# A change to a kernel

A Trainium2 kernel in raw Bass. Each change is traced through the code before it is run; then its result is given, and at the end why.

## The inputs

From the reference program:

~~~python
D_MODEL = 1024
BATCH = 1
SEQ = 512
DEPTH = 1
ROPE_THETA = 500000.0
NORM_EPS = 1e-6
BLOCK_Q = 128
MLA_HEADS = 8
MLA_NOPE_DIM = 64
MLA_ROPE_DIM = 32
MLA_QK_DIM = MLA_NOPE_DIM + MLA_ROPE_DIM
MLA_V_DIM = 64
MLA_Q_RANK = 384
MLA_KV_RANK = 256
MLA_WIDTH = MLA_HEADS * MLA_V_DIM
DIFF_HEADS = 4
DIFF_HEAD_DIM = 64
DIFF_V_DIM = 2 * DIFF_HEAD_DIM
DIFF_ROT_DIM = DIFF_HEAD_DIM // 4
DIFF_QK_WIDTH = DIFF_HEADS * 2 * DIFF_HEAD_DIM
DIFF_WIDTH = DIFF_HEADS * DIFF_V_DIM
N_BRANCHES = 2
IN_SIZES = (MLA_Q_RANK, MLA_KV_RANK, MLA_ROPE_DIM, DIFF_QK_WIDTH, DIFF_QK_WIDTH, DIFF_WIDTH, N_BRANCHES * D_MODEL)
IN_WIDTH = MLA_Q_RANK + MLA_KV_RANK + MLA_ROPE_DIM + 2 * DIFF_QK_WIDTH + DIFF_WIDTH + N_BRANCHES * D_MODEL
FFN_HIDDEN = ((-(-8 * D_MODEL // 3) + 255) // 256) * 256
CHUNK = 64
EPS = 1e-6
ATT_HEADS = 16
ATT_KV_HEADS = 2
HEAD_DIM = 64
ATT_GROUP = ATT_HEADS // ATT_KV_HEADS
ATT_WIDTH = ATT_HEADS * HEAD_DIM
KV_WIDTH = ATT_KV_HEADS * HEAD_DIM
def setup_inputs(seed=0):
    out = dict(first_inputs(seed))
    for name, value in second_inputs(seed + 1).items():
        if name != "x":
            out[name + "_2"] = value
    return out
def setup_inputs(seed=0):
    import zlib
    import numpy as np
    out = dict(_drawn_inputs(seed))
    spreads = {}
    factors = {'norm_mix_g': 3.063,
     'b_gate': 3.195,
     'mla_q_norm_g': 8.0,
     'mla_kv_norm_g': 8.0,
     'diff_lambda_k1': 8.0,
     'diff_lambda_q2': 8.0,
     'diff_subln_g': 6.647,
     'norm_ffn_g': 3.972,
     'norm_final_g': 2.842,
     'norm_g_2': 3.021,
     'b_merge_2': 24.562,
     'att_sinks_2': 64.0,
     'sg_b_2': 2.905,
     'sg_ln_g_2': 8.0,
     'sg_ln_b_2': 29.666}
    for name, (base, spread) in spreads.items():
        noise = np.random.default_rng([zlib.crc32(name.encode()), seed]).standard_normal(out[name].shape)
        drawn = base * np.exp(spread * noise) if base else spread * noise
        out[name] = __import__('jax').numpy.asarray(drawn.astype(out[name].dtype))
    for name, factor in factors.items():
        out[name] = (out[name] * factor).astype(out[name].dtype)
    return out
~~~

## The kernel

This version passes the check below. Parts that the changes do not touch are left out, as marked.

~~~python
import math
from contextlib import ExitStack
import concourse.bass as bass
from concourse import mybir
ALU = mybir.AluOpType
ACT = mybir.ActivationFunctionType
AX = mybir.AxisListType
F32 = mybir.dt.float32
F32R = mybir.dt.float32r
I32 = mybir.dt.int32
P = 128
S = 512
TT = S // P
D = 1024
KD = D // P
# ... lines 16 to 18 left out
MH, MN, MR, MV = 8, 64, 32, 64
MQ = MN + MR
QR, KVR = 384, 256
LAT = QR + KVR + MR
DH, DD, DV = 4, 64, 128
# ... lines 24 to 26 left out
AH, AG, AD = 16, 2, 64
# ... lines 28 to 30 left out
ROW0 = {}
# ... lines 32 to 39 stand in the diff
_u = 0
for _n, _c in COUNTS:
    U0[_n] = _u
# ... lines 43 to 48 left out
for _n, _c in COUNTS:
    for _i in range(_c):
# ... lines 51 to 57 left out
        elif _at == _per - 1:
            for _b in range(4):
                FULL[_g + _b // 2, _b % 2] = ("first", _first + _b + 1) if _b < 3 else ("used", len(GROUP))
            _first, _g = _first + 3, _g + 2
def group_of(u):
# ... lines 63 to 93 stand in the diff
    return 2 * (g - sum(a < g for a in ACT_FREED)) + m + 1
# ... lines 95 to 101 left out
def build(nc, A):
    with ExitStack() as ctx:
        def sem(name):
            return ctx.enter_context(nc.semaphore(name))
        def sems(names):
            return [sem(n) for n in names.split()]
        def keep(name, shape, dt=F32):
            return ctx.enter_context(nc.sbuf_tensor(name, shape, dt))
        def overlay(*tensors):
            with ExitStack() as sub:
                return [sub.enter_context(nc.sbuf_tensor(n, s, d)) for n, s, d in tensors]
# ... lines 113 to 123 left out
        assert NROWS <= 64
# ... lines 125 to 156 stand in the diff
        with ExitStack() as b2:
            def b2keep(name, shape, dt=F32):
                return b2.enter_context(nc.sbuf_tensor(name, shape, dt))
            def b2share(*tensors):
                with ExitStack() as sub:
                    return [sub.enter_context(nc.sbuf_tensor(n, s, d)) for n, s, d in tensors]
# ... lines 163 to 177 left out
        ps_s = ctx.enter_context(nc.psum_tensor("ps_s", [P, 2, S], F32))
        ps_t = ctx.enter_context(nc.psum_tensor("ps_t", [P, S], F32))
# ... lines 180 to 200 left out
        first_bank_full, bank_free, bank_free_act = sems("first_bank_full bank_free bank_free_act")
# ... lines 202 to 208 left out
        dve_chain, act_chain, pool_chain = sems("dve_chain act_chain pool_chain")
        (norm_squared, rstd_made, norm_scaled, norm_scaled_act, norm_turned, norm_hi, norm_lo) = sems(
            "norm_squared rstd_made norm_scaled norm_scaled_act norm_turned norm_hi norm_lo")
        angle_ready, sincos_made, lam_summed, lam_exp = sems("angle_ready sincos_made lam_summed lam_exp")
# ... lines 213 to 218 stand in the diff
         diff_rinv_made) = sems(
            "diff_s_full diff_max_made diff_exp_made diff_p_ready diff_t_full diff_pt_made diff_pv_done "
            "diff_rinv_made")
        (o_copied, o_squared, diff_rstd_made, o_scaled, o_turned, od_hi_made, od_made) = sems(
            "o_copied o_squared diff_rstd_made o_scaled o_turned od_hi_made od_made")
        merged, merged_hi, merged_lo, h_hi_made, h_lo_made = sems("merged merged_hi merged_lo h_hi_made h_lo_made")
# ... lines 225 to 241 left out
        wbm, wbd, wout = chunks(A["w_branch_mla"]), chunks(A["w_branch_diff"]), chunks(A["w_out"])
# ... lines 243 to 246 left out
        def unit_source(u):
# ... lines 248 to 260 left out
            if name in ("out", "wo"):
# ... lines 262 to 268 stand in the diff
            if name == "qn":
# ... lines 270 to 274 left out
            if name == "mv":
                return ukv[:, :, :, MN:MN + MV], 2, 512
# ... lines 277 to 284 stand in the diff
                m = {"att": wao, "sgo": wso}[name]
                return m[:, :, c0:c0 + w], 8, w
# ... lines 287 to 291 left out
        def _(sp):
# ... lines 293 to 300 left out
            def straight(u):
                if u >= 2:
                    sp.wait_ge(w_lo_made, u - 1)
                load(u, u % 2, *unit_source(u))
# ... lines 305 to 356 left out
                sp.dma_start(ov[:, t, :], res[:, t, :]).then_inc(out_written, 16)
# ... lines 358 to 364 stand in the diff
            pool.memset(ident[:, :], 1.0).then_inc(pool_chain, 1)
            pool.memset(tmp[:, 0, 0:P], 0.0).then_inc(pool_chain, 1)
            pool.memset(tmp[:, 1, :], 0.0).then_inc(pool_chain, 1)
# ... lines 368 to 380 left out
            G = nc.gpsimd
            linked = [4]
            def linked_after(ins):
# ... lines 384 to 389 stand in the diff
                linked_after(G.tensor_scalar(v, diff_ssq, 1.0 / DV, EPS, ALU.mult, ALU.add))
                if hd:
                    pool.wait_ge(o_scaled, TT * hd)
# ... lines 393 to 404 left out
        def _(act):
            def hi(u):
                s = u % 2
                src, k, w = unit_source(u)
                act.wait_ge(w_landed[s], landed_count(u))
                if u >= 2:
                    act.wait_ge(w_used, u - 1)
                nc.scalar.activation(w_hi[:, s, 0:k * w], stage[:, s, 0:k * w], ACT.Copy).then_inc(w_hi_made, 1)
            def bank(u, b):
                g, m = group_of(u) + b // 2, b % 2
                by, count = FULL[g, m]
                if by == "first":
                    act.wait_ge(first_bank_full, count)
                else:
                    act.wait_ge(w_used, count)
                return ps_mm[:, 2 * (g % 2) + m, :]
            def hi_half(u, h):
                s = u % 2
                src, k, w = unit_source(u)
                act.wait_ge(w_landed[s], landed_count(u))
                if u >= 2:
                    act.wait_ge(w_used, u - 1)
                n = k * w // 2
                ins = nc.scalar.activation(w_hi[:, s, h * n:(h + 1) * n], stage[:, s, h * n:(h + 1) * n], ACT.Copy)
                if h:
                    ins.then_inc(w_hi_made, 1)
            def squares(src, out, acc, signal):
                nc.scalar.activation(out, src, ACT.Square, accum_out=acc).then_inc(signal, 1)
            def norm_hi_chunk(row, base, k):
                act.wait_ge(norm_turned, base + k + 1)
                nc.scalar.activation(act_hi[:, k, :], side_bank(k), ACT.Copy,
                                     scale=col[:, ROW0[row] + k:ROW0[row] + k + 1]).then_inc(norm_hi, 1)
            def norm_hi_chunks(row, base):
# ... lines 438 to 445 stand in the diff
                                         ).then_inc(signal, 1)
# ... lines 447 to 479 left out
            act.wait_ge(bank_free, freed(2, 1))
            for t in range(TT):
                squares(lat[:, t, 0:QR], tmp[:, 0, 0:QR], ssq[:, t:t + 1], lat_squared)
# ... lines 483 to 510 stand in the diff
                    dst, i, scale = (qm, v - U0["qn"], MQ ** -0.5) if v < U0["qp"] else (km, v - U0["kn"], 1.0)
                    for m in range(2):
                        nc.scalar.activation(dst[0:MN, 4 * i + 2 * m + 1, :], bank(v, m)[MN:P, :],
                                             ACT.Copy, scale=scale).then_inc(nope_kept, 1)
                if v == U0["kn"] + 1 or v == U0["mv"]:
# ... lines 516 to 523 stand in the diff
                    nc.scalar.activation(om_hi[rr, h // 2, :], ps_o[rr, :], ACT.Copy).then_inc(o_hi_made, 1)
                if LAG <= p < NP + LAG:
# ... lines 526 to 540 left out
                                         accum_out=rsum[:, p % 4:p % 4 + 1]).then_inc(exp_made, 1)
# ... lines 542 to 554 stand in the diff
                if 0 <= hd < DH and r == 0:
                    act.wait_ge(diff_pv_done, 4 * hd + 4)
                    act.wait_ge(diff_rinv_made, hd + 1)
                    if hd:
                        act.wait_ge(o_turned, hd)
                    for t in range(TT):
                        c = 4 * (hd % 2) + t
                        nc.scalar.activation(o_sb[:, t * P:(t + 1) * P], ps_o[:, t * P:(t + 1) * P], ACT.Copy,
# ... lines 563 to 569 stand in the diff
                    q = p - LAG
# ... lines 571 to 587 left out
                if 0 <= hd < DH and r == 0:
# ... lines 589 to 596 stand in the diff
                if c >= 0:
                    act.wait_ge(merged, c + 1)
                    nc.scalar.activation(act_hi[:, c, :], gates[:, c, :], ACT.Copy, scale=0.5).then_inc(merged_hi, 1)
# ... lines 600 to 663 left out
            def z_bank(u, m):
                if u > U0["zs"]:
                    act.wait_ge(bank_free, freed(u - 1, m))
                nc.scalar.activation(tmp[:, m, :], bank(u, m), ACT.Tanh, scale=0.5
                                     ).then_inc(z_tanh, 1)
# ... lines 669 to 679 left out
            for p in range(WIN_STEPS + 1):
# ... lines 681 to 702 left out
                                             ).then_inc(win_exp_made, 1)
# ... lines 704 to 714 stand in the diff
                for m in range(2):
                    c = 2 * i + m
                    act.wait_ge(bank_free, freed(u - 1, m))
# ... lines 718 to 773 left out
        def _(dve):
# ... lines 775 to 782 left out
            def lo(u):
                s = u % 2
                src, k, w = unit_source(u)
                dve.wait_ge(w_hi_made, u + 1)
                V.tensor_tensor(w_lo[:, s, 0:k * w], stage[:, s, 0:k * w], w_hi[:, s, 0:k * w].bitcast(F32),
                                ALU.subtract).then_inc(w_lo_made, 1)
            def lo_half(u, h):
                s = u % 2
                src, k, w = unit_source(u)
                dve.wait_ge(w_hi_made, u + 1)
                n = k * w // 2
                ins = V.tensor_tensor(w_lo[:, s, h * n:(h + 1) * n], stage[:, s, h * n:(h + 1) * n],
                                      w_hi[:, s, h * n:(h + 1) * n].bitcast(F32), ALU.subtract)
                if h:
                    ins.then_inc(w_lo_made, 1)
            def bank(u, b):
                g, m = group_of(u) + b // 2, b % 2
                by, count = FULL[g, m]
                if by == "first":
                    dve.wait_ge(first_bank_full, count)
                else:
                    dve.wait_ge(w_used, count)
                return ps_mm[:, 2 * (g % 2) + m, :]
            def rsqrt_of(n, made=None, c0=0):
# ... lines 807 to 809 left out
                for step in range(3):
                    after(link(V.tensor_tensor(t, y, y, ALU.mult)))
                    after(link(V.scalar_tensor_tensor(out=t, in0=t, scalar=-0.5, in1=v, op0=ALU.mult, op1=ALU.mult)))
                    ins = V.scalar_tensor_tensor(out=y, in0=t, scalar=1.5, in1=y, op0=ALU.add, op1=ALU.mult)
# ... lines 814 to 863 left out
            for k in range(KD):
                dve.wait_ge(norm_hi, k + 1)
                if k < 4:
                    cc = slice(512 * k, 512 * k + 512)
                    ins = V.tensor_tensor(w_lo[:, 0, cc], stage[:, 0, cc], w_hi[:, 0, cc].bitcast(F32), ALU.subtract)
# ... lines 869 to 923 left out
            for t in range(TT):
                V.tensor_scalar(lat[:, t, 0:QR], lat[:, t, 0:QR], rstd[:, t:t + 1], None, ALU.mult
# ... lines 926 to 932 stand in the diff
                V.scalar_tensor_tensor(out=lt_lo[:, i, :], in0=side_bank(i), scalar=col[:, row:row + 1],
                                       in1=lt_hi[:, i, :].bitcast(F32), op0=ALU.mult, op1=ALU.subtract
# ... lines 935 to 941 stand in the diff
            t = tmp[rr, 1, :]
            after(link(V.stream_shuffle(t, src, swap16)))
            after(link(V.tensor_tensor(t, t, rope_m[rr, 1, :], ALU.mult)))
            after(link(V.tensor_tensor(tmp[rr, 0, :], src, rope_m[rr, 0, :], ALU.mult)))
# ... lines 946 to 952 stand in the diff
                t = tmp[:, m, :]
                c0 = link(V.stream_shuffle(t, src, swap))
                V.scalar_tensor_tensor(out=dst, in0=src, scalar=scale, in1=tab[:, 0, :], op0=ALU.mult, op1=ALU.mult
                                       ).then_inc(bank_free, 1)
                after(c0)
                after(link(V.scalar_tensor_tensor(out=t, in0=t, scalar=scale, in1=tab[:, 1, :], op0=ALU.mult,
                                                  op1=ALU.mult)))
                dve.wait_ge(bank_free, freed(u, m))
                if signal is not None:
                    V.tensor_tensor(dst, dst, t, ALU.add).then_inc(signal, 1)
                    dve.wait_ge(signal, count)
                else:
                    after(link(V.tensor_tensor(dst, dst, t, ALU.add)))
            for u in range(U0["qn"], U0["mv"]):
                if u != U0["kn"]:
                    lo(u + 1)
                for m in range(2):
# ... lines 970 to 975 left out
                    if u < U0["qp"]:
                        i = u - U0["qn"]
                        dve.wait_ge(nope_kept, 2 * i + m + 1)
                        V.tensor_scalar(qm[0:MN, 4 * i + 2 * m, :], src[0:MN, :], MQ ** -0.5, None, ALU.mult
                                        ).then_inc(bank_free, 1)
                    else:
                        i = u - U0["kn"]
                        dve.wait_ge(nope_kept, 4 + 2 * i + m + 1)
# ... lines 984 to 989 stand in the diff
                    n = P * (p % 4 + 1)
                    b = p % 4
                    dve.wait_ge(s_full, p + 1)
# ... lines 993 to 1002 left out
                if 1 <= p <= NP:
# ... lines 1004 to 1008 left out
# ... lines 1009 to 1040 stand in the diff
                    for e in range(2):
# ... lines 1042 to 1061 left out
                if 0 <= hd < DH and r == 2:
                    dve.wait_ge(diff_rstd_made, hd + 1)
# ... lines 1064 to 1079 stand in the diff
                                           ).then_inc(merged_lo, 1)
# ... lines 1081 to 1159 left out
            def z_bank(u, m, c, n):
                dve.wait_ge(z_tanh, n + 1)
                V.scalar_tensor_tensor(out=gu[:, c, :], in0=tmp[:, m, :], scalar=1.0, in1=bank(u, m), op0=ALU.add,
                                       op1=ALU.mult).then_inc(bank_free, 1)
# ... lines 1164 to 1188 left out
            for p in range(WIN_STEPS + 2):
# ... lines 1190 to 1221 left out
                if p >= LAG + 1 and (p - LAG - 1) % 4 == 3 and p - LAG - 1 < NP:
                    g8 = (p - LAG - 1) // 4
                    dve.wait_ge(win_pv_done, 4 * g8 + 4)
# ... lines 1225 to 1235 stand in the diff
                for m in range(2):
# ... lines 1237 to 1319 left out
        def _(pe):
# ... lines 1321 to 1392 left out
            acts_x = (act_hi, act_lo)
            def straight(u, kind, acts, a=0, b=None, chunk_waits=None, w_by_chunk=False):
                src, k, w = unit_source(u)
                g = group_of(u)
# ... lines 1397 to 1408 stand in the diff
                             start=True, stop=True)
# ... lines 1410 to 1430 left out
            turn_chunks(x_sc, 1, 0)
# ... lines 1432 to 1439 stand in the diff
                    pe.wait_ge(lat_lo, i - 3)
                for t in range(TT):
                    if i < 5:
                        ins = T.transpose(side_bank(i)[:, t * P:(t + 1) * P], lat[:, t, i * P:(i + 1) * P], ident[:, :])
# ... lines 1444 to 1451 stand in the diff
            for i in range(3):
                straight(U0["qn"] + i, "F", lat_q)
# ... lines 1454 to 1459 left out
            for p in range(MLA_STEPS):
# ... lines 1461 to 1472 left out
                if q >= 0:
# ... lines 1474 to 1476 left out
                        pe.wait_ge(pt_made, q)
# ... lines 1478 to 1484 stand in the diff
                        pe.wait_ge(bank_free, freed(U0["mv"], 3))
# ... lines 1486 to 1488 left out
                    rr = slice((h % 2) * MV, (h % 2) * MV + MV)
                    for j in range(t + 1):
# ... lines 1491 to 1500 stand in the diff
            NP = 4 * DH
            for p in range(DIFF_STEPS):
                if p < NP:
                    h, t = p // 4, p % 4
                    n = P * (t + 1)
# ... lines 1506 to 1513 stand in the diff
                if 0 <= q < NP:
# ... lines 1515 to 1518 left out
                    if q >= 7 and (q - 7) % 4 == 0:
                        pe.wait_ge(od_made, (q - 7) // 4 + 1)
# ... lines 1521 to 1527 stand in the diff
                    if t == 0 and h:
# ... lines 1529 to 1533 left out
                if q >= 6 and (q - 6) % 4 == 0:
                    hd = (q - 6) // 4
                    pe.wait_ge(o_scaled, 4 * hd + 4)
                    pe.wait_ge(diff_pt_made, min(q + 1, NP))
                    for t in range(TT):
# ... lines 1539 to 1545 stand in the diff
            turn_chunks(n_sc, 2, KD)
            uf = U0["ffn"]
            gf = group_of(uf)
            for h in range(2):
                unit(uf + h, (uf + h) % 2, (gf + h) % 2, lambda m: bank_due(gf + h, m), "F", 8, 256, acts_x,
                     chunk_waits=(norm_lo, KD) if h == 0 else None)
# ... lines 1552 to 1585 left out
            for p in range(WIN_STEPS):
# ... lines 1587 to 1605 left out
                if 0 <= q < NP:
# ... lines 1607 to 1613 left out
                    for e in range(2):
                        for kb in range(0 if q // 8 else 1, 2):
# ... lines 1616 to 1622 stand in the diff
                    pe.wait_ge(win_pt_made, min(q + 1, NP))
# ... lines 1624 to 1697 left out
~~~

## The check

Each version is built for the chip and then run in the instruction-level simulator with its race detector on. The run must end, and the outputs must be finite and agree with the reference within bounds. A version can fail by a data race, a semaphore race, a deadlock, NaN or inf, wrong values, a read of memory that it has not written, or a refusal by the build. The simulator fills memory that was never written with NaN and refuses most reads of bytes that still belong to an earlier tile.

## Change 1, to the kernel above

~~~diff
--- before.py
+++ after.py
@@ -32,8 +32,8 @@
 for _n, _c in ROWS:
     ROW0[_n] = sum(c for _, c in ROWS[:len(ROW0)])
 NROWS = sum(c for _, c in ROWS)
-COUNTS = [("lat", 3), ("gate_a", 4), ("qn", 2), ("qp", 1), ("kn", 2), ("mv", 1), ("gate_b", 4), ("dq", 2), ("dk", 2),
-          ("dv", 2), ("mrg_m", 4), ("mrg_d", 4), ("out", 4), ("ffn", 22), ("down", 12),
+COUNTS = [("lat", 3), ("dv", 2), ("qn", 2), ("qp", 1), ("kn", 2), ("mv", 1), ("dk", 2), ("dq", 2),
+          ("gate_m", 8), ("gate_b", 4), ("mrg_d", 4), ("out", 4), ("ffn", 22), ("down", 12),
           ("q2", 4), ("kv2", 1), ("za", 4), ("zs", 4), ("u2", 4), ("vs", 4), ("ga", 4), ("att", 4), ("gs", 4),
           ("sgo", 4), ("wo", 4)]
 U0 = {}
@@ -63,31 +63,39 @@
     return GROUP[u]
 def window_head(i, e):
     return 4 * (i // 2) + i % 2 + 2 * e
-ACT_FREED = ([group_of(U0[n]) + i for n in ("gate_a", "gate_b") for i in range(4)]
+ACT_FREED = ([group_of(U0[n]) + i for n in ("dk", "dq") for i in range(2)]
+             + [group_of(U0["gate_m"]) + 2 * i for i in range(4)]
+             + [group_of(U0["gate_b"]) + i for i in range(4)]
              + [group_of(U0["ffn"]) + 2 * j for j in range(KF // 2)]
              + [group_of(U0[n]) + i for n in ("za", "ga", "gs") for i in range(4)])
 LAG = 3
 class Stream:
-    def __init__(self, name, units, per, weights):
-        self.name, self.per = name, per
-        self.cuts = [units * per * sum(weights[:p]) // sum(weights) for p in range(len(weights) + 1)]
+    def __init__(self, first, per, weights):
+        self.first, self.per = first, per
+        total, begins = sum(per), [sum(per[:i]) for i in range(len(per))]
+        self.cuts = [total * sum(weights[:p]) // sum(weights) for p in range(len(weights) + 1)]
         def step_of(n):
             return next(p for p in range(len(weights)) if self.cuts[p + 1] > n)
+        self.begins = begins
         self.banks = {}
         self.starts = {}
-        for i in range(units):
-            self.starts[step_of(i * per)] = U0[name] + i
+        for i, (n0, n) in enumerate(zip(begins, per)):
+            self.starts.setdefault(step_of(n0), []).append(first + i)
             for m in range(2):
-                self.banks.setdefault(step_of(i * per + (m + 1) * per // 2 - 1) + 1, []).append((i, m))
+                self.banks.setdefault(step_of(n0 + (m + 1) * n // 2 - 1) + 1, []).append((first + i, m))
     def started(self, p):
-        return self.starts.get(p)
+        return self.starts.get(p, ())
+    def pieces(self, p):
+        a, b = self.cuts[p], self.cuts[p + 1]
+        return [(self.first + i, max(a, n0) - n0, min(b, n0 + n) - n0)
+                for i, (n0, n) in enumerate(zip(self.begins, self.per)) if a < b and n0 < b and a < n0 + n]
 MLA_STEPS = 4 * MH + LAG
-MLA_STREAM = Stream("gate_b", 4, 48, [0, 0, 1] + [2] * (MLA_STEPS - 3))
+MLA_STREAM = Stream(U0["dk"], [48] * 4, [0, 0, 1] + [2] * (MLA_STEPS - 3))
 DIFF_STEPS = 4 * DH + LAG + 4
-DIFF_STREAM = Stream("mrg_m", 4, 24, [2] * 4 * DH + [3] * LAG + [4, 4, 4, 0])
+DIFF_STREAM = Stream(U0["gate_m"] + 1, [24, 48, 24, 48, 24, 48, 24], [2] * 4 * DH + [3] * LAG + [4, 4, 4, 0])
 WIN_PIECES = 32
 WIN_STEPS = WIN_PIECES + LAG + 2
-WIN_STREAM = Stream("zs", 4, 48, [1] * WIN_STEPS)
+WIN_STREAM = Stream(U0["zs"], [48] * 4, [1] * WIN_STEPS)
 def act_freed(g, m):
     return 2 * sum(a < g for a in ACT_FREED) + m + 1
 def dve_freed(g, m):
@@ -125,32 +133,24 @@
         small = keep("small", [P, 384])
         rope2 = keep("rope2", [P, 2, S])
         tmp = keep("tmp", [P, 2, S])
-        (rope_m, rope_d, pt) = overlay(("rope_m", [P, 2, S], F32), ("rope_d", [P, 2, S], F32), ("pt", [P, 2, S], F32))
+        (rope_m, rope_d, pt, dq) = overlay(("rope_m", [P, 2, S], F32), ("rope_d", [P, 2, S], F32), ("pt", [P, 2, S], F32),
+                                           ("dq", [P, 2, S], F32))
         (p2, o_sb, o_sq) = overlay(("p2", [P, 2, S], F32), ("o_sb", [P, S], F32), ("o_sq", [P, S], F32))
         res = keep("res", [P, TT, D])
         (x_in, x_sc, rows, lamv, pos_i, pos_i2, pos_f, rt) = overlay(
             ("x_in", [P, TT, D], F32), ("x_sc", [P, TT, D], F32), ("rows", [P, P], F32), ("lamv", [P, 4, DD], F32),
             ("pos_i", [P, S], I32), ("pos_i2", [P, S], I32), ("pos_f", [P, 2, S], F32), ("rt", [P, 4, S], F32))
-        with ExitStack() as b1:
-            def b1keep(name, shape, dt=F32):
-                return b1.enter_context(nc.sbuf_tensor(name, shape, dt))
-            gates = b1keep("gates", [P, 16, S])
-            with ExitStack() as sub:
-                lt_hi = sub.enter_context(nc.sbuf_tensor("lt_hi", [P, 5, S], F32R))
-                lt_lo = sub.enter_context(nc.sbuf_tensor("lt_lo", [P, 5, S], F32R))
-            om_hi = b1keep("om_hi", [P, 4, S], F32R)
-            om_lo = b1keep("om_lo", [P, 4, S], F32R)
-            prob = b1keep("prob", [P, 4, S])
-            with ExitStack() as sub:
-                qm, km, vm = [sub.enter_context(nc.sbuf_tensor(n, s, F32)) for n, s in (
-                    ("qm", [P, MH, S]), ("km", [P, MH, S]), ("vm", [P, TT, MH * MV]))]
-            with ExitStack() as sub:
-                sub.enter_context(nc.sbuf_tensor("pad_lat", [P, MH, S], F32))
-                lat = sub.enter_context(nc.sbuf_tensor("lat", [P, TT, LAT], F32))
-            with ExitStack() as sub:
-                dq, dk, dv = [sub.enter_context(nc.sbuf_tensor(n, [P, TT, S], F32)) for n in ("dq", "dk", "dv")]
-                od_hi = sub.enter_context(nc.sbuf_tensor("od_hi", [P, DH, S], F32R))
-                od_lo = sub.enter_context(nc.sbuf_tensor("od_lo", [P, DH, S], F32R))
+        (qm, km, vm, dk, dv, om_hi, om_lo, prob, qd) = overlay(
+            ("qm", [P, MH, S], F32), ("km", [P, MH, S], F32), ("vm", [P, TT, MH * MV], F32), ("dk", [P, DH, S], F32),
+            ("dv", [P, TT, S], F32), ("om_hi", [P, 4, S], F32R), ("om_lo", [P, 4, S], F32R), ("prob", [P, 4, S], F32),
+            ("qd", [P, 2 * DH, S], F32R))
+        (kd_hi, kd_lo, gates, _, od) = overlay(
+            ("kd_hi", [P, 2 * DH, S], F32R), ("kd_lo", [P, 2 * DH, S], F32R), ("gates", [P, 8, S], F32),
+            ("pad_od", [P, 16, S], F32), ("od", [P, DH, 2, S], F32R))
+        (gates_b,) = overlay(("gates_b", [P, 8, S], F32))
+        (_, lt_hi, lt_lo, _, lat) = overlay(
+            ("pad_lt", [P, 28, S], F32), ("lt_hi", [P, 5, S], F32R), ("lt_lo", [P, 5, S], F32R),
+            ("pad_lat", [P, 2, S], F32), ("lat", [P, TT, LAT], F32))
         (h_hi, h_lo, sl, gf_b) = overlay(("h_hi", [P, KF, S], F32R), ("h_lo", [P, KF, S], F32R),
                                          ("sl", [P, 2, S], F32), ("gf_b", [P, D], F32))
         (n_sc,) = overlay(("n_sc", [P, TT, D], F32))
@@ -213,6 +213,8 @@
         (lat_squared, lat_scaled, lat_turned, lat_hi, lat_lo, kpe_spread) = sems(
             "lat_squared lat_scaled lat_turned lat_hi lat_lo kpe_spread")
         nope_kept, qp_roped, q_spread = sems("nope_kept qp_roped q_spread")
+        d_swapped, d_roped, qd_hi_made, qd_lo_made, kd_hi_made, kd_lo_made = sems(
+            "d_swapped d_roped qd_hi_made qd_lo_made kd_hi_made kd_lo_made")
         (s_full, max_made, exp_made, p_ready, t_full, pt_made, pv_done, o_hi_made, o_free) = sems(
             "s_full max_made exp_made p_ready t_full pt_made pv_done o_hi_made o_free")
         (diff_s_full, diff_max_made, diff_exp_made, diff_p_ready, diff_t_full, diff_pt_made, diff_pv_done,
@@ -262,7 +264,10 @@
                 return wide({"out": wout, "wo": wo2}[name], 512 * (i // 2), i % 2)
             if name == "down":
                 return wide(w_down, 512 * (i // 6), i % 6, DOWN_K)
-            if name == "gate_a":
+            if name == "gate_m":
+                c0 = 256 * (i // 2)
+                if i % 2:
+                    return wbm[:, :, c0:c0 + w], 4, w
                 return w_in[:, :, C_G + c0:C_G + c0 + w], 8, w
             if name == "gate_b":
                 return w_in[:, :, C_G + 1024 + c0:C_G + 1024 + c0 + w], 8, w
@@ -277,8 +282,6 @@
             if name in ("dq", "dk"):
                 b = {"dq": C_DQ, "dk": C_DK}[name]
                 return w_in[:, :, b + c0:b + c0 + w], 8, w
-            if name == "mrg_m":
-                return wbm[:, :, c0:c0 + w], 4, w
             if name == "mrg_d":
                 return wbd[:, :, c0:c0 + w], 4, w
             if name in ("att", "sgo"):
@@ -358,7 +361,7 @@
             sp.wait_ge(out_written, 16 * TT)
         def landed_count(u):
             def dmas(v):
-                return 3 if U0["qn"] <= v < U0["kn"] else 2 if U0["kn"] <= v < U0["gate_b"] else 1
+                return 3 if U0["qn"] <= v < U0["kn"] else 2 if U0["kn"] <= v < U0["dk"] else 1
             return 16 * sum(dmas(v) for v in range(u % 2, u + 1, 2))
         @block.gpsimd
         def _(pool):
@@ -384,6 +387,14 @@
                 linked[0] += 1
                 ins.then_inc(pool_chain, 1)
                 pool.wait_ge(pool_chain, linked[0])
+            for n in range(2 * DH):
+                dst = dk[:, n, :] if n < DH else dq[:, n % 2, :]
+                t = tmp[:, n % 2, :]
+                pool.wait_ge(d_swapped, n + 1)
+                pool.wait_ge(sincos_made, 2)
+                linked_after(G.tensor_tensor(dst, dst, rope_d[:, 0, :], ALU.mult))
+                linked_after(G.tensor_tensor(t, t, rope_d[:, 1, :], ALU.mult))
+                G.tensor_tensor(dst, dst, t, ALU.add).then_inc(d_roped, 1)
             v, y, t = diff_var, diff_rstd, diff_nt
             for hd in range(DH):
                 pool.wait_ge(o_squared, TT * (hd + 1))
@@ -438,8 +449,29 @@
                 for k in range(KD):
                     norm_hi_chunk(row, base, k)
             def gate_bank(u, m, c):
-                nc.scalar.activation(gates[:, c, :], bank(u, m), ACT.Tanh, scale=0.5,
+                nc.scalar.activation((gates, gates_b)[c // 8][:, c % 8, :], bank(u, m), ACT.Tanh, scale=0.5,
                                      bias=hcol[:, ROW0["b_gate"] + c:ROW0["b_gate"] + c + 1]).then_inc(bank_free_act, 1)
+            def diff_bank(u, m):
+                n = 2 * (u - U0["dk"]) + m
+                if n < DH:
+                    nc.scalar.activation(dk[:, n, :], bank(u, m), ACT.Copy).then_inc(bank_free_act, 1)
+                else:
+                    if n >= DH + 2:
+                        act.wait_ge(qd_lo_made, 2 * (n - DH - 1))
+                    nc.scalar.activation(dq[:, n % 2, :], bank(u, m), ACT.Copy, scale=DD ** -0.5
+                                         ).then_inc(bank_free_act, 1)
+            def diff_q_hi(hd):
+                act.wait_ge(d_roped, DH + hd + 1)
+                for e in range(2):
+                    rr = slice(e * DD, e * DD + DD)
+                    nc.scalar.activation(qd[rr, 2 * hd + e, :], dq[rr, hd % 2, :], ACT.Copy).then_inc(qd_hi_made, 1)
+            def diff_k_hi(hd):
+                act.wait_ge(d_roped, hd + 1)
+                act.wait_ge(s_full, 4 * MH)
+                for e in range(2):
+                    for half in range(2):
+                        nc.scalar.activation(kd_hi[half * DD:half * DD + DD, 2 * hd + e, :], dk[e * DD:e * DD + DD, hd, :],
+                                             ACT.Copy).then_inc(kd_hi_made, 1)
             def scale_tiles(out, src, c0=0, signal=norm_scaled_act):
                 for t, n in ((1, D), (3, D // 2)):
                     nc.scalar.activation(out[:, t, 0:n], src[:, t, 0:n], ACT.Copy, scale=rstd[:, c0 + t:c0 + t + 1]
@@ -483,28 +515,18 @@
                 act.wait_ge(lat_squared, 2 * t + 1)
                 squares(lat[:, t, QR:QR + KVR], tmp[:, 0, 0:KVR], ssq[:, 4 + t:5 + t], lat_squared)
                 act.wait_ge(lat_squared, 2 * t + 2)
-            for m in range(2):
-                gate_bank(3, m, m)
             hi(5)
-            for m in range(2):
-                gate_bank(4, m, 2 + m)
             for i in range(5):
                 row = ROW0["mla_q_norm_g"] + i
                 act.wait_ge(lat_turned, i + 1)
                 nc.scalar.activation(lt_hi[:, i, :], side_bank(i), ACT.Copy, scale=col[:, row:row + 1]
                                      ).then_inc(lat_hi, 1)
-            hi(6)
-            for m in range(2):
-                gate_bank(5, m, 4 + m)
-            hi(7)
-            for m in range(2):
-                gate_bank(6, m, 6 + m)
             def spread_q(h):
                 if h % 4 == 0:
                     act.wait_ge(qp_roped, h // 4 + 1)
                 nc.scalar.activation(qm[MN:MQ, h, :], prob[32 * (h % 4):32 * (h % 4) + 32, 2 + h // 4, :],
                                      ACT.Copy).then_inc(q_spread, 1)
-            for u in range(U0["qn"] + 1, U0["gate_b"] + 1):
+            for u in range(U0["qn"] + 1, U0["dk"] + 1):
                 hi(u)
                 v = u - 1
                 if v < U0["qp"] or U0["kn"] <= v < U0["mv"]:
@@ -516,8 +538,8 @@
                     for h in range(2 * (v - U0["kn"]) - 2, 2 * (v - U0["kn"])):
                         spread_q(h)
             NP = 4 * MH
-            for p in range(MLA_STEPS + 1):
-                if p > LAG and (p - LAG - 1) % 4 == 3:
+            for p in range(MLA_STEPS + 3):
+                if p > LAG and (p - LAG - 1) % 4 == 3 and p - LAG - 1 < NP:
                     h = (p - LAG - 1) // 4
                     rr = slice((h % 2) * MV, (h % 2) * MV + MV)
                     act.wait_ge(pv_done, p - LAG)
@@ -542,13 +564,20 @@
                 if p < 2:
                     spread_q(4 + 2 * p)
                     spread_q(5 + 2 * p)
-                for i, m in MLA_STREAM.banks.get(p, ()):
-                    gate_bank(U0["gate_b"] + i, m, 8 + 2 * i + m)
+                for u, m in MLA_STREAM.banks.get(p, ()):
+                    diff_bank(u, m)
+                for u, m in MLA_STREAM.banks.get(p - 2, ()):
+                    if u >= U0["dq"]:
+                        diff_q_hi(2 * (u - U0["dq"]) + m)
+                if NP < p <= NP + DH:
+                    diff_k_hi(p - NP - 1)
                 for h in range(2):
-                    if MLA_STREAM.started(p - 1 - h) is not None:
-                        hi_half(MLA_STREAM.started(p - 1 - h) + 1, h)
-            for u in range(U0["dq"] + 1, U0["mrg_m"] + 1):
-                hi(u)
+                    for u in MLA_STREAM.started(p - 1 - h):
+                        hi_half(u + 1, h)
+                if p == MLA_STEPS + 1:
+                    hi(U0["gate_m"] + 1)
+            for m in range(2):
+                gate_bank(U0["gate_m"], m, m)
             NP = 4 * DH
             for p in range(DIFF_STEPS + 1):
                 hd, r = (p - LAG - 4) // 4, (p - LAG - 4) % 4
@@ -563,7 +592,7 @@
                                              scale=diff_rinv[:, c:c + 1]).then_inc(o_copied, 1)
                 if 0 <= hd < DH and r == 3:
                     act.wait_ge(o_turned, hd + 1)
-                    nc.scalar.activation(od_hi[:, hd, :], ps_t[:, :], ACT.Copy,
+                    nc.scalar.activation(od[:, hd, 0, :], ps_t[:, :], ACT.Copy,
                                          scale=col[:, ROW0["diff_subln_g"]:ROW0["diff_subln_g"] + 1]
                                          ).then_inc(od_hi_made, 1)
                 if LAG <= p < NP + LAG:
@@ -589,8 +618,18 @@
                     for t in range(TT):
                         act.wait_ge(o_copied, 4 * hd + t + 1)
                         squares(o_sb[:, t * P:(t + 1) * P], o_sq[:, t * P:(t + 1) * P], diff_ssq[:, t:t + 1], o_squared)
-                if DIFF_STREAM.started(p - 1) is not None:
-                    hi(DIFF_STREAM.started(p - 1) + 1)
+                for u, m in DIFF_STREAM.banks.get(p, ()):
+                    i = u - U0["gate_m"]
+                    if i % 2 == 0:
+                        if i == 4 and m == 0:
+                            act.wait_ge(kd_lo_made, 4 * DH)
+                        gate_bank(u, m, i + m)
+                for u in DIFF_STREAM.started(p - 1):
+                    hi(u + 1)
+            for i in range(4):
+                hi(U0["gate_b"] + i + 1)
+                for m in range(2):
+                    gate_bank(U0["gate_b"] + i, m, 8 + 2 * i + m)
             for c in range(-1, 8):
                 if c % 2 and c < 7:
                     hi(U0["mrg_d"] + (c + 1) // 2 + 1)
@@ -704,11 +743,11 @@
                 if p >= 1 and (p - 1) % 4 == 3 and p - 1 < NP:
                     act.wait_ge(sink_diff, (p - 1) // 4 + 1)
                     nc.scalar.activation(esink, dsink, ACT.Exp).then_inc(sink_exp, 1)
-                for i, m in WIN_STREAM.banks.get(p, ()):
-                    z_bank(U0["zs"] + i, m)
+                for u, m in WIN_STREAM.banks.get(p, ()):
+                    z_bank(u, m)
                 for h in range(2):
-                    if WIN_STREAM.started(p - 1 - h) is not None:
-                        hi_half(WIN_STREAM.started(p - 1 - h) + 1, h)
+                    for u in WIN_STREAM.started(p - 1 - h):
+                        hi_half(u + 1, h)
             for i in range(4):
                 u = U0["u2"] + i
                 hi(u + 1)
@@ -926,7 +965,7 @@
                                 ).then_inc(lat_scaled, 1)
                 V.tensor_scalar(lat[:, t, QR:QR + KVR], lat[:, t, QR:QR + KVR], rstd[:, 4 + t:5 + t], None, ALU.mult
                                 ).then_inc(lat_scaled, 1)
-            lo(5)
+            lo(U0["qn"])
             for i in range(5):
                 row = ROW0["mla_q_norm_g"] + i
                 dve.wait_ge(lat_hi, i + 1)
@@ -935,7 +974,6 @@
                                        ).then_inc(lat_lo, 1)
             swap16 = [i ^ 16 for i in range(32)]
             swap8 = [i ^ 8 if i < 16 else i for i in range(32)]
-            lo(6)
             dve.wait_ge(lat_turned, 6)
             rr = slice(MN, MQ)
             src = side_bank(5)[MN:MQ, :]
@@ -946,7 +984,9 @@
             after(link(V.tensor_tensor(tmp[rr, 0, :], tmp[rr, 0, :], t, ALU.add)))
             for h in range(MH):
                 V.tensor_copy(km[MN:MQ, h, :], tmp[rr, 0, :]).then_inc(kpe_spread, 1)
-            lo(7)
+            dve.wait_ge(sincos_made, 3)
+            for t in range(TT):
+                V.tensor_copy(dv[:, t, :], bank(U0["dv"] + 1, t)).then_inc(bank_free, 1)
             dve.wait_ge(kpe_spread, MH)
             def rope_bank(u, m, dst, tab, swap, scale=1.0, signal=None, count=None):
                 src = bank(u, m)
@@ -984,6 +1024,19 @@
                         V.tensor_copy(km[0:MN, 4 * i + 2 * m, :], src[0:MN, :]).then_inc(bank_free, 1)
             for t in range(TT):
                 V.tensor_copy(vm[:, t, :], bank(U0["mv"], t)).then_inc(bank_free, 1)
+            def diff_q_lo(hd):
+                for e in range(2):
+                    rr, other = slice(e * DD, e * DD + DD), slice((1 - e) * DD, (1 - e) * DD + DD)
+                    dve.wait_ge(qd_hi_made, 2 * hd + e + 1)
+                    V.tensor_tensor(qd[other, 2 * hd + e, :], dq[rr, hd % 2, :], qd[rr, 2 * hd + e, :].bitcast(F32),
+                                    ALU.subtract).then_inc(qd_lo_made, 1)
+            def diff_k_lo(hd):
+                for e in range(2):
+                    rr = slice(e * DD, e * DD + DD)
+                    for half in range(2):
+                        dve.wait_ge(kd_hi_made, 4 * hd + 2 * e + 2)
+                        V.tensor_tensor(kd_lo[half * DD:half * DD + DD, 2 * hd + e, :], dk[rr, hd, :],
+                                        kd_hi[rr, 2 * hd + e, :].bitcast(F32), ALU.subtract).then_inc(kd_lo_made, 1)
             NP = 4 * MH
             for p in range(MLA_STEPS + 3):
                 if p < NP:
@@ -1009,32 +1062,37 @@
                     V.tensor_scalar(prob[:, b, 0:n], prob[:, b, 0:n], rinv[:, b:b + 1], None, ALU.mult
                                     ).then_inc(p_ready, 1)
                 if p < 2:
-                    lo_half(U0["gate_b"], p)
+                    lo_half(U0["dk"], p)
+                for u, m in MLA_STREAM.banks.get(p, ()):
+                    n = 2 * (u - U0["dk"]) + m
+                    dve.wait_ge(bank_free_act, act_freed(group_of(u), m))
+                    if n >= 2:
+                        dve.wait_ge(d_roped, n - 1)
+                    V.stream_shuffle(tmp[:, n % 2, :], dk[:, n, :] if n < DH else dq[:, n % 2, :], swap8
+                                     ).then_inc(d_swapped, 1)
+                for u, m in MLA_STREAM.banks.get(p - 2, ()):
+                    if u >= U0["dq"]:
+                        diff_q_lo(2 * (u - U0["dq"]) + m)
+                if NP < p <= NP + DH:
+                    diff_k_lo(p - NP - 1)
                 for h in range(2):
-                    if MLA_STREAM.started(p - 3 - h) is not None:
-                        lo_half(MLA_STREAM.started(p - 3 - h) + 1, h)
-            for name, dst in (("dq", dq), ("dk", dk)):
-                for i in range(2):
-                    u = U0[name] + i
-                    lo(u + 1)
-                    for m in range(2):
-                        rope_bank(u, m, dst[:, 2 * i + m, :], rope_d, swap8, DD ** -0.5 if name == "dq" else 1.0)
-            for i in range(2):
-                u = U0["dv"] + i
-                lo(u + 1)
-                for t in range(TT if i else 0):
-                    V.tensor_copy(dv[:, t, :], bank(u, t)).then_inc(bank_free, 1)
-            def gated(u, m, c):
-                V.scalar_tensor_tensor(out=gates[:, c, :], in0=gates[:, c, :], scalar=1.0, in1=bank(u, m),
+                    for u in MLA_STREAM.started(p - 3 - h):
+                        lo_half(u + 1, h)
+                if p == MLA_STEPS + 1:
+                    lo(U0["gate_m"] + 1)
+            def gated(u, m, c, gate_unit):
+                dve.wait_ge(bank_free_act, act_freed(group_of(gate_unit), m))
+                g = (gates, gates_b)[c // 8][:, c % 8, :]
+                V.scalar_tensor_tensor(out=g, in0=g, scalar=1.0, in1=bank(u, m),
                                        op0=ALU.add, op1=ALU.mult).then_inc(bank_free, 1)
             NP = 4 * DH
             for p in range(DIFF_STEPS + 1):
                 hd, r = (p - LAG - 4) // 4, (p - LAG - 4) % 4
                 if 0 <= hd < DH and r == 3:
                     dve.wait_ge(od_hi_made, hd + 1)
-                    V.scalar_tensor_tensor(out=od_lo[:, hd, :], in0=ps_t[:, :],
+                    V.scalar_tensor_tensor(out=od[:, hd, 1, :], in0=ps_t[:, :],
                                            scalar=col[:, ROW0["diff_subln_g"]:ROW0["diff_subln_g"] + 1],
-                                           in1=od_hi[:, hd, :].bitcast(F32), op0=ALU.mult, op1=ALU.subtract
+                                           in1=od[:, hd, 0, :].bitcast(F32), op0=ALU.mult, op1=ALU.subtract
                                            ).then_inc(od_made, 1)
                 if p < NP:
                     n = P * (p % 4 + 1)
@@ -1064,16 +1122,20 @@
                     for t in range(TT):
                         V.tensor_scalar(o_sb[:, t * P:t * P + P], o_sb[:, t * P:t * P + P], diff_rstd[:, t:t + 1], None,
                                         ALU.mult).then_inc(o_scaled, 1)
-                for i, m in DIFF_STREAM.banks.get(p, ()):
-                    gated(U0["mrg_m"] + i, m, 2 * i + m)
-                if DIFF_STREAM.started(p - 2) is not None:
-                    lo(DIFF_STREAM.started(p - 2) + 1)
+                for u, m in DIFF_STREAM.banks.get(p, ()):
+                    i = u - U0["gate_m"]
+                    if i % 2:
+                        gated(u, m, i - 1 + m, u - 1)
+                for u in DIFF_STREAM.started(p - 2):
+                    lo(u + 1)
+            for i in range(4):
+                lo(U0["gate_b"] + i + 1)
             for c in range(-1, 8):
                 if c >= 0:
                     u, m = U0["mrg_d"] + c // 2, c % 2
-                    gated(u, m, 8 + c)
+                    gated(u, m, 8 + c, U0["gate_b"] + c // 2)
                     dve.wait_ge(bank_free, freed(u, m))
-                    V.tensor_tensor(gates[:, c, :], gates[:, c, :], gates[:, 8 + c, :], ALU.add).then_inc(merged, 1)
+                    V.tensor_tensor(gates[:, c, :], gates[:, c, :], gates_b[:, c, :], ALU.add).then_inc(merged, 1)
                     dve.wait_ge(merged_hi, c + 1)
                     V.scalar_tensor_tensor(out=act_lo[:, c, :], in0=gates[:, c, :], scalar=0.5,
                                            in1=act_hi[:, c, :].bitcast(F32), op0=ALU.mult, op1=ALU.subtract
@@ -1225,11 +1287,12 @@
                     V.tensor_tensor(a_tok[:, g8 % 2, :].rearrange("p (h n) -> p h n", h=8),
                                     ps_o[:, :].rearrange("p (h n) -> p h n", h=8),
                                     rden2.unsqueeze(2).broadcast_to([P, 8, AD]), ALU.mult).then_inc(a_kept, 1)
-                for i, m in WIN_STREAM.banks.get(p, ()):
-                    z_bank(U0["zs"] + i, m, 2 * i + m, 2 * i + m)
+                for u, m in WIN_STREAM.banks.get(p, ()):
+                    n = 2 * (u - U0["zs"]) + m
+                    z_bank(u, m, n, n)
                 for h in range(2):
-                    if WIN_STREAM.started(p - 3 - h) is not None:
-                        lo_half(WIN_STREAM.started(p - 3 - h) + 1, h)
+                    for u in WIN_STREAM.started(p - 3 - h):
+                        lo_half(u + 1, h)
             for i in range(4):
                 u = U0["u2"] + i
                 lo(u + 1)
@@ -1397,12 +1460,8 @@
                 unit(u, u % 2, g % 2, lambda m: bank_due(g, m), kind, k, w, acts, a, b,
                      chunk_waits=chunk_waits, w_by_chunk=w_by_chunk)
             def stream(st, p, acts):
-                a, b = st.cuts[p], st.cuts[p + 1]
-                while a < b:
-                    i = a // st.per
-                    e = min(b, (i + 1) * st.per)
-                    straight(U0[st.name] + i, "F", acts, a - i * st.per, e - i * st.per)
-                    a = e
+                for u, a, b in st.pieces(p):
+                    straight(u, "F", acts(u), a, b)
             def keep_warm(n):
                 for _ in range(n):
                     T.matmul(ps_o[:, :], ident_r[:, :], window_r[:, :, :].rearrange("p e n -> p (e n)"),
@@ -1432,8 +1491,7 @@
             wide_unit(0, acts_x, chunk_waits=(norm_lo, 0), w_by_chunk=True)
             wide_unit(1, acts_x, chunk_waits=(norm_lo, 0))
             straight(2, "T", acts_x)
-            straight(3, "F", acts_x)
-            straight(4, "F", acts_x)
+            wide_unit(U0["dv"], acts_x)
             pe.wait_ge(lat_scaled, 2 * TT)
             for i in range(6):
                 if i >= 4:
@@ -1444,8 +1502,7 @@
                     else:
                         ins = T.transpose(side_bank(i)[0:MQ, t * P:(t + 1) * P], lat[:, t, LAT - MQ:LAT], ident[:, :])
                 ins.then_inc(lat_turned, 1)
-            straight(5, "F", acts_x)
-            straight(6, "F", acts_x)
+            wide_unit(U0["dv"] + 1, acts_x)
             lat_q = (lt_hi[:, 0:3, :], lt_lo[:, 0:3, :])
             lat_kv = (lt_hi[:, 3:5, :], lt_lo[:, 3:5, :])
             pe.wait_ge(lat_lo, 5)
@@ -1478,7 +1535,7 @@
                     for j in range(t + 1):
                         ins = T.transpose(ps_t[:, j * P:(j + 1) * P], prob[:, q % 4, j * P:(j + 1) * P], ident[:, :])
                     ins.then_inc(t_full, 1)
-                stream(MLA_STREAM, p, acts_x)
+                stream(MLA_STREAM, p, lambda u: acts_x)
                 if q >= 0:
                     h, t = q // 4, q % 4
                     if q == 0:
@@ -1491,10 +1548,7 @@
                         ins = T.matmul(ps_o[rr, t * P:(t + 1) * P], vm[:, j, h * MV:(h + 1) * MV],
                                        pt[:, q % 2, j * P:(j + 1) * P], start=(j == 0), stop=(j == t))
                     ins.then_inc(pv_done, 1)
-            for i in range(4):
-                straight(U0["dq"] + i, "F", acts_x)
-            for i in range(2):
-                wide_unit(U0["dv"] + i, acts_x)
+            straight(U0["gate_m"], "F", acts_x)
             pe.wait_ge(bank_free, freed(U0["dv"] + 1, 3))
             pe.wait_ge(o_free, MH)
             om = (om_hi, om_lo)
@@ -1506,8 +1560,12 @@
                     for e in range(2):
                         if p >= 1:
                             pe.wait_ge(diff_exp_made, 2 * (p - 1) + e + 1)
-                        rr = slice(e * DD, e * DD + DD)
-                        T.matmul(ps_s[:, e, 0:n], dq[rr, h, t * P:(t + 1) * P], dk[rr, h, 0:n], start=True, stop=False)
+                        if t == 0 and e == 0:
+                            pe.wait_ge(qd_lo_made, 2 * h + 2)
+                            pe.wait_ge(kd_lo_made, 4 * h + 4)
+                        for k in (kd_hi, kd_lo):
+                            T.matmul(ps_s[:, e, 0:n], qd[:, 2 * h + e, t * P:(t + 1) * P], k[:, 2 * h + e, 0:n],
+                                     start=(k is kd_hi), stop=False)
                         T.matmul(ps_s[:, e, n - P:n], ident_r[:, :], causal_r[:, :], start=False, stop=True
                                  ).then_inc(diff_s_full, 1)
                 q = p - LAG
@@ -1521,7 +1579,7 @@
                     for j in range(t + 1):
                         ins = T.transpose(ps_t[:, j * P:(j + 1) * P], prob[:, q % 4, j * P:(j + 1) * P], ident[:, :])
                     ins.then_inc(diff_t_full, 1)
-                stream(DIFF_STREAM, p, om)
+                stream(DIFF_STREAM, p, lambda u: om if (u - U0["gate_m"]) % 2 else acts_x)
                 if 0 <= q < NP:
                     h, t = q // 4, q % 4
                     pe.wait_ge(diff_pt_made, q + 1)
@@ -1539,7 +1597,10 @@
                         ins = T.transpose(ps_t[:, t * P:(t + 1) * P], o_sb[:, t * P:(t + 1) * P], ident[:, :])
                     ins.then_inc(o_turned, 1)
             for i in range(4):
-                straight(U0["mrg_d"] + i, "F", (od_hi, od_lo), chunk_waits=(od_made, 0) if i == 0 else None)
+                straight(U0["gate_b"] + i, "F", acts_x)
+            pe.wait_ge(od_made, DH)
+            for i in range(4):
+                straight(U0["mrg_d"] + i, "F", (od[:, :, 0, :], od[:, :, 1, :]))
             for i in range(4):
                 wide_unit(U0["out"] + i, acts_x, chunk_waits=(merged_lo, 0) if i < 2 else None)
             keep_warm(6)
@@ -1616,7 +1677,7 @@
                             c = (2 * e + kb) * P
                             ins = T.transpose(ps_t[:, c:c + P], prob2[:, q % 4, c:c + P], ident[:, :])
                     ins.then_inc(win_t_full, 1)
-                stream(WIN_STREAM, p, acts_x)
+                stream(WIN_STREAM, p, lambda u: acts_x)
                 if q >= 4 and q % 4 == 0:
                     g8 = (q - 4) // 4
                     pe.wait_ge(a_kept, g8 + 1)
~~~

### Trace

1. Hunks in order.
- COUNTS: lat 0-2, dv 3-4, qn 5-6, qp 7, kn 8-9, mv 10, dk 11-12, dq 13-14, gate_m 15-22, gate_b 23-26, mrg_d 27-30.
- ACT_FREED and Stream: units of unequal length; `started` now returns lists.
- Buffers: new overlays; dq follows pt.
- Semaphores: `d_swapped`, `d_roped`, `qd_*`, `kd_*`.
- SP: gate_m sources, `landed_count`.
- Pool: rotation of 8 dk/dq chunks.
- ACT: `diff_bank`, `diff_q_hi`, `diff_k_hi`, gate banks in the DIFF loop, gate_b loop.
- DVE: early dv copies, shuffles, `diff_q_lo`, `diff_k_lo`, `gated` with a wait, `lo` calls.
- PE: dv moved, two score matmuls over 128 rows, mixed DIFF stream, gate_b after the loop.

2. Layout, in units of 2 KiB per partition. `overlay` closes its stack, so successive overlays share a base. qm 0-8, km 8-16, vm 16-20, dk 20-24, dv 24-28, om_hi 28-32, om_lo 32-36, prob 36-40, qd 40-48. Second set: kd_hi 0-8, kd_lo 8-16, gates 16-24, pad to 40, od 40-48. gates_b is 0-8. lt_hi is 28-33, lt_lo 33-38, lat 40-45.25. The top stays at 48. The rope overlay grows to 8 units, exactly the size of `res`, which starts at the same base; the total does not grow.

3. Are aliases overwritten early? kd_hi over qm waits `s_full, 4 * MH`, after the last read of qm and km. prob[2:4] at 38-40 misses lt_lo. gates[0:4] over vm comes after gate_m, queued behind the last MLA matmul on PE. gates[4] over dk waits `kd_lo_made, 4 * DH` = 16. od[hd] over qd[2hd], qd[2hd+1] follows that head's last output. dv touches the end of rt (20.75-24.75), and `dve.wait_ge(sincos_made, 3)` stands before the copies; the producer of the third increment is not printed.

4. Is the rotation safe? Chunk n uses tmp[n%2]; the DVE shuffle waits `d_roped, n - 1`, so n=2 waits for chunk 0. ACT reloads dq[0] at n=6 after `qd_lo_made` 2, both halves of head 0. Pool links both multiplies before the add. The last MLA bank falls in step 34, is listed at 35, and its hi/lo come at p=37; both loops reach 37.

5. Operands. `diff_q_lo` reads dq[rr] and qd[rr], both starting at rr, and writes the other half. `diff_k_lo` reads dk[rr] and kd_hi[rr] alike. The Trainium skill's page on VectorE warns of two SBUF inputs in different quadrants; these share one. Stacked q_hi/q_lo against duplicated k_hi, then k_lo, gives all four products. `kd_hi_made` 4hd+2e+2 covers both halves of e.

6. Bank counts. dv takes groups 3-4, so `bank_free` goes from 6 to 10, as `dve_freed` gives for (3,3): 2*3+4 = 10. dk is groups 12-13, the first act-freed group, count 1. `landed_count` keeps 3 DMAs for qn and qp, and 2 for kn and mv.

7. DIFF stream arithmetic. Weights: sixteen 2s, three 3s, then 4,4,4,0; sum 53. Total pieces 24+48+24+48+24+48+24 = 240. Begins: unit 16 at 0, 17 at 24, 18 at 72, 19 at 96, 20 at 144, 21 at 168, 22 at 216. Cuts: cuts[2]=18, cuts[3]=27, cuts[8]=72, cuts[9]=81, cuts[10]=90, cuts[11]=99, cuts[16]=144, cuts[17]=158, cuts[18]=172, cuts[20]=203, cuts[21]=221. `step_of` needs cuts[p+1] > n, so the starts are steps 0, 2, 8, 10, 16, 17, 20.

8. Does preparation keep up? ACT calls `hi(u+1)` at start+1, DVE `lo(u+1)` at start+2. First trip: unit 17 starts at 2, lo(17) at DVE p=2. Middle: unit 19 starts at 10, lo(19) at p=10. Unit 20 starts at 16 and unit 21 at 17, one step apart. hi(21) is at ACT p=17, lo(21) at DVE p=18, last in that trip. PE step 17 runs pieces 158 to 172: the last 10 of unit 20 and pieces 0-4 of unit 21.

9. Can DVE reach lo(21) while PE stands in step 17's stream? DVE p=18 has hd=(18-7)//4=2, r=3, and begins with `dve.wait_ge(od_hi_made, hd + 1)`, value 3. ACT issues that increment at p=18, r=3, after `act.wait_ge(o_turned, hd + 1)`, value 3. PE gives the third `o_turned` where `(q - 6) % 4 == 0` with hd=2: q=14, p=17. That block stands after `stream(DIFF_STREAM, p, ...)` in the same step. The cycle is: PE step 17 stream, lo(21), `od_hi_made` 3, `o_turned` 3, PE step 17 tail.

10. Does some other line break it? DVE p=17 has started(15), which is empty, so lo(21) is not issued earlier. `gated(20, 1)` at p=18 needs only the end of unit 20, before unit 21 on PE, and is no help. In the earlier version unit spacing was 24 of 96 pieces, at least three steps, so the collision could not arise. The body of `unit`, with its wait on `w_lo_made`, is left out. If its pieces go product by product with that wait at the first w_lo product, four pieces could pass without it. If it waits at the unit's start, or in chunk 0 of a chunk-major order, the cycle closes.

11. Remaining places. Unit 22 starts at 20, three steps after 21, lo(22) at p=19. After the loop, lo(24) to lo(27) match hi. gates_b over kd_hi is written after gate_b matmuls, behind all score matmuls on PE. `od_made, DH` precedes the mrg_d units.

12. Weighing. Buffers, counts and operands hold up in the printed lines. The step 17/18 cycle depends on fixed program order, not timing, so once PE waits for the low weights of unit 21 in its first four pieces every schedule stops there. The forecast is a deadlock, with the unseen position of that wait as the remaining doubt.

Verdict before the run: it deadlocks (chance of passing: 22 in 100).

### Result

The version deadlocked.

~~~text
DeadlockException: Deadlock detected!
simulate(): machine quiescent with 8 timeline(s) still parked — deadlock:
  Core 0: DVE waits for ACT, ACT waits for PE, PE waits for DVE.
  The program has branches, so an instruction said to be still to come may never run.
  Core 0: DVE is stuck at I-2852 (TensorScalarPtr, kernel.py:1093): od_hi_made (Sem180) is 2 and must be >= 3. ACT I-1121 (Activation, kernel.py:595) would add 1, but ACT is stuck at it; 1 more instruction would add to it.
  Core 0: ACT is stuck at I-1121 (Activation, kernel.py:595): o_turned (Sem179) is 2 and must be >= 3. PE I-5593 (Matmult, kernel.py:1597) would add 1, but comes 12 instructions after I-5579, where PE is stuck; 1 more instruction would add to it.
  Core 0: PE is stuck at I-5579 (EventSemaphore, just before kernel.py:1416): w_lo_made (Sem103) is 21 and must be >= 22. DVE I-2857 (TensorTensor, kernel.py:826) would add 1, but comes 3 instructions after I-2852, where DVE is stuck; 68 more instructions would add to it.
  Core 0: SP is stuck at I-125 (DMACopy, kernel.py:303): w_lo_made (Sem103) is 21 and must be >= 22. DVE I-2857 (TensorTensor, kernel.py:826) would add 1, but comes 3 instructions after I-2852, where DVE is stuck; 68 more instructions would add to it.
  Core 0: PL is stuck at I-466 (TensorScalarPtr, kernel.py:401): o_squared (Sem176) is 12 and must be >= 16. ACT I-1136 (Activation, kernel.py:443) would add 1, but comes 10 instructions after I-1121, where ACT is stuck; 3 more instructions would add to it
~~~

## Trying a fix

Step 9 of the trace found this cycle. DVE waits for `od_hi_made` 3, ACT for `o_turned` 3, PE for `w_lo_made` 22, which is `lo(21)`. The repair issues `lo` before that `od_hi_made` wait; ACT's `hi(21)` precedes its own stopping place.

~~~diff
--- before.py
+++ after.py
@@ -1089,4 +1089,6 @@
             for p in range(DIFF_STEPS + 1):
                 hd, r = (p - LAG - 4) // 4, (p - LAG - 4) % 4
+                for u in DIFF_STREAM.started(p - 2):
+                    lo(u + 1)
                 if 0 <= hd < DH and r == 3:
                     dve.wait_ge(od_hi_made, hd + 1)
@@ -1127,6 +1129,4 @@
                     if i % 2:
                         gated(u, m, i - 1 + m, u - 1)
-                for u in DIFF_STREAM.started(p - 2):
-                    lo(u + 1)
             for i in range(4):
                 lo(U0["gate_b"] + i + 1)
~~~

ACT issues `hi(21)` in trip 17, so `lo(21)` at the head of DVE trip 18 needs nothing from PE's step 17 tail. The order of `lo` calls and all counts stay. The other calls move forward inside their trips, each one trip after its `hi`, which left-out waits could upset. The larger risk is a data race or wrong value in the gate_b and mrg_d part, which the deadlock hid. Chance of passing: 82 in 100.

The patched version passed the check.

The run confirms that the moved `lo` call breaks the cycle and that no second fault stood behind it in the check; the patched version was not run on a chip. The patch cures the fault and adds no wait. It gives up only a place in the order: DVE now takes each `lo` of this stream, with its wait on `w_hi_made`, before the other work of its trip. That the left-out waits allow this was a forecast, which the run bears out.

## Why change 1 failed

The rule comes from the code: each engine's stream is in order, so a wait whose increment lies behind itself, through other engines' waits, never ends. A chip would hang too; not run. Before the change the stream's four units of 24 pieces started at steps 0, 6, 13 and 18. The low weights of the second, third and fourth, issued two trips after the preceding start, that is in trips 2, 8 and 15, were therefore due well before their first pieces.

The trace in hindsight. The forecast was right. Steps 7 to 9 decided it, and they hold when recounted. Step 10 rested on the left-out body of `unit`. The result settles that doubt: PE was stuck on `w_lo_made` before its step 17 turn, so the first four pieces of unit 21 do reach that wait. The patched version passed, which bears out steps 11 and 12 in finding no further fault in buffers, counts and operands.

To carry over. When the units of a streamed work list change in number or length, recompute each unit's start step and check that the preparation of its weights, issued a fixed number of steps after the preceding unit's start, does not sit behind a wait that the consumer satisfies only after that unit's pieces.
